# A change to a kernel

A Trainium2 kernel in Tile. Each change is traced through the code before it is run; then its result is given, and at the end why.

## The inputs

From the reference program:

~~~python
D_MODEL = 1024
BATCH = 1
SEQ = 1024
DEPTH = 1
PLE_DIM = 256
NORM_EPS = 1e-6
S5_WIDTH = 512
S5_GROUP = 16
S5_GROUPS = S5_WIDTH // S5_GROUP
S5_STATE = 64
S5_DT_MIN = 1e-3
S5_DT_MAX = 1e-1
LRU_WIDTH = 1280
LRU_HEADS = 10
LRU_HEAD_DIM = LRU_WIDTH // LRU_HEADS
LRU_C = 8.0
CONV_WIDTH = 4
IN_SPLITS = (
    S5_WIDTH,
    2 * S5_WIDTH,
    2 * S5_WIDTH + LRU_WIDTH,
    2 * S5_WIDTH + 2 * LRU_WIDTH,
    2 * S5_WIDTH + 2 * LRU_WIDTH + D_MODEL,
)
IN_COLS = 2 * S5_WIDTH + 2 * LRU_WIDTH + 2 * D_MODEL
kernel_name = 'hybrid_s5_rglru_gated_parallel'
~~~

The reference program's inputs, by name, type and shape:

~~~text
x: float32 [1, 1024, 1024]
p: float32 [1, 1, 1024, 256]
g_pre: float32 [1, 1024]
w_in: float32 [1, 1024, 5632]
s5_a_re: float32 [1, 32, 64]
s5_a_im: float32 [1, 32, 64]
s5_log_dt: float32 [1, 32]
s5_b_re: float32 [1, 32, 64, 16]
s5_b_im: float32 [1, 32, 64, 16]
s5_c_re: float32 [1, 32, 16, 64]
s5_c_im: float32 [1, 32, 16, 64]
s5_d: float32 [1, 512]
w_glu: float32 [1, 512, 1024]
w_bs: float32 [1, 512, 1024]
conv_w: float32 [1, 4, 1280]
conv_b: float32 [1, 1280]
lru_w_a: float32 [1, 10, 128, 128]
lru_b_a: float32 [1, 1280]
lru_w_x: float32 [1, 10, 128, 128]
lru_b_x: float32 [1, 1280]
lru_lambda: float32 [1, 1280]
w_bl: float32 [1, 1280, 1024]
w_out: float32 [1, 1024, 1024]
g_post: float32 [1, 1024]
w_ple: float32 [1, 256, 1024]
w_ple_gate: float32 [1, 1024, 1024]
~~~

## The kernel

This version passes the check below. Parts that the changes do not touch are left out, as marked.

~~~python
import math
from contextlib import ExitStack
import concourse.bass as bass
import concourse.tile as tile
from concourse import mybir
from concourse._compat import with_exitstack
from concourse.masks import make_identity
F32 = mybir.dt.float32
F32R = mybir.dt.float32r
I32 = mybir.dt.int32
AF = mybir.ActivationFunctionType
ALU = mybir.AluOpType
PSUM = bass.MemoryType.PSUM
DRAM = bass.MemoryType.DRAM
P = 128
NT = 1024
HT = 512
ND = 8
NS = 4
NL = 10
EPS = 1e-6
MAGIC = 12582912.0
# ... lines 23 to 25 left out
TWO_PI = (6.28125, 0.0019340515136718750, 1.2552365660667419e-06, -4.6957524e-10)
CPAR = (("g_pre", 8), ("g_post", 8), ("lam", 10), ("b_a", 10), ("b_x", 10), ("conv_b", 10), ("conv_w", 40))
SPAR = (("a_re", 16), ("a_im", 16), ("log_dt", 16), ("d_skip", 32),
        ("b_re", 256), ("b_im", 256), ("c_re", 256), ("c_im", 256))
PARTS = ("A11", "S2", "A12", "S3", "S1", "A22", "S4")
# ... lines 31 to 33 left out
    def chunk(names):
        first = len(blocks)
        blocks.extend(names)
        return (first, len(names))
    def cut(c):
        for o in range(0, c[1], 4):
            quads.append(("plain", c, o, min(4, c[1] - o)))
    def col(name, m, ks):
        return [(name, k, m) for k in ks]
    def plain(names):
        for o in range(0, len(names), 8):
            cut(chunk(names[o:o + 8]))
    def pairs(name, rows, nk, gates=None, parts=PARTS):
        h = nk // 2
        lo, hi = range(h), range(h, nk)
        c0 = chunk([b for ks in (lo, hi) for r in rows for b in col(name, r[0], ks)])
        c1 = chunk([b for ks in (lo, hi) for r in rows for b in col(name, r[1], ks)])
        for n, part in enumerate(parts):
            quads.append((part, c0, c1, 4))
            if n == 0 and gates is not None:
                plain([("w_a", gates, 0), ("w_x", gates, 0)])
# ... lines 55 to 80 left out
        for _ in range(2):
# ... lines 82 to 84 left out
BLOCKS, QUADS = weight_plan()
class Weights:
    RING = 6
    RAW = 4
    def __init__(self, ctx, tc, src):
        self.nc = tc.nc
        self.src = src
        self.rawp = ctx.enter_context(tc.tile_pool(name="wraw", bufs=self.RAW))
        self.tmp = ctx.enter_context(tc.tile_pool(name="wtmp", bufs=1))
        self.ring = ctx.enter_context(tc.tile_pool(name="wring", bufs=self.RING))
        self.raws = {}
        self.live = [[], []]
# ... lines 97 to 102 left out
    def load(self, c):
        if c[1] == 2:
            t = self.tmp.tile([P, 2 * P], F32, tag="rawg", name=f"wraw{self.loads}")
        else:
            t = self.rawp.tile([P, 8 * P], F32, tag="raw", name=f"wraw{self.loads}")
        self.loads += 1
        self.nc.sync.dma_start(t[:, :c[1] * P], self.src[:, c[0] * P:(c[0] + c[1]) * P])
        return t
    def fetch(self, upto):
        while self.fetched <= min(upto, len(QUADS) - 1):
            q = QUADS[self.fetched]
            need = 2 if q[0] == "A11" else 1 if q[0] == "plain" and q[2] == 0 else 0
            small = need == 1 and q[1][1] == 2
            live = self.live[small] = [i for i in self.live[small] if i >= len(self.done)]
            if need + len(live) > (1 if small else self.RAW):
                return
            if need:
                last = self.fetched + (6 if need == 2 else 1 if q[1][1] > 4 else 0)
                last += need == 2 and self.fetched + 1 < len(QUADS) and QUADS[self.fetched + 1][0] == "plain"
                live += [last] * need
                self.raws[self.fetched] = [self.load(c) for c in q[1:1 + need]]
            elif q[0] == "plain":
                self.raws[self.fetched] = self.raws[self.fetched - 1]
            self.fetched += 1
    def sum(self, upto):
        G = self.nc.gpsimd
        while len(self.ready) <= min(upto, len(QUADS) - 1):
            i = len(self.ready)
            self.fetch(i)
            q = QUADS[i]
            s = self.sums
            def add(name, a, b, op, into=None):
                if into is None:
                    s[name] = self.tmp.tile([P, HT], F32, tag=name, name=f"w{name}_{i}")
                else:
                    s[name] = s[into]
                G.tensor_tensor(s[name], s[a], s[b], op)
            if q[0] == "plain":
                _, c, o, n = q
                self.ready.append((self.raws[i][0][:, o * P:(o + n) * P], n))
                continue
            if q[0] == "A11":
                r0, r1 = self.raws[i]
                s.update(A11=r0[:, :HT], A12=r0[:, HT:], A21=r1[:, :HT], A22=r1[:, HT:])
            elif q[0] == "S2":
                add("S1", "A21", "A22", ALU.add)
                add("S2", "S1", "A11", ALU.subtract)
            elif q[0] == "S3":
                add("S3", "A11", "A21", ALU.subtract, "A21")
            elif q[0] == "S4":
                add("S4", "A12", "S2", ALU.subtract, "S2")
            self.ready.append((s[q[0]], 4))
    def make(self, upto):
        nc = self.nc
        while len(self.done) <= min(upto, len(QUADS) - 1):
            i = len(self.done)
            self.sum(i)
            src, n = self.ready[i]
            t = self.ring.tile([P, 2, 4, P], F32R, tag="q", name=f"wq{i}")
            hi = t[:, 0].rearrange("p b m -> p (b m)")[:, :n * P]
            lo = t[:, 1].rearrange("p b m -> p (b m)")[:, :n * P]
            nc.scalar.activation(hi, src, AF.Copy)
            nc.gpsimd.tensor_tensor(lo, src, hi.bitcast(F32), ALU.subtract)
            self.done.append(t)
    def next(self):
        self.make(self.pos)
        t = self.done[self.pos]
        n = QUADS[self.pos][3]
        self.pos += 1
        return [(t[:, 0, b, :], t[:, 1, b, :]) for b in range(n)]
    def ahead(self, held=1):
        n = self.pos + self.RING - 1 - held
        self.make(n)
        self.fetch(n + 8)
        self.sum(n + 2)
@with_exitstack
# ... lines 179 to 187 left out
):
    nc = tc.nc
    V, S, G, T = nc.vector, nc.scalar, nc.gpsimd, nc.tensor
    const = ctx.enter_context(tc.tile_pool(name="const", bufs=1))
    dram = ctx.enter_context(tc.tile_pool(name="dram", bufs=1, space=DRAM))
    pp = ctx.enter_context(tc.tile_pool(name="pp", bufs=6, space=PSUM))
    px = ctx.enter_context(tc.tile_pool(name="px", bufs=2, space=PSUM))
    W = Weights(ctx, tc, w)
    pages = ctx.enter_context(tc.tile_pool(name="pages", bufs=1))
    page_pool = {i: pages for i in range(14)}
    def page(i, name, dt=F32R):
        return page_pool[i].tile([P, 2 * NT], dt, tag=f"pg{i}", name=name)
    ple_d = dram.tile([ND, P, NT], F32, name="ple_d")
    sgl_d = dram.tile([ND, P, NT], F32, name="sgl_d")
    sgs_d = dram.tile([ND, P, NT], F32, name="sgs_d")
    sil_d = dram.tile([NS, P, NT], F32, name="sil_d")
    ms_d = dram.tile([ND, P, NT], F32, name="ms_d")
    yl_d = dram.tile([NL, P, NT], F32, name="yl_d")
    u_d = dram.tile([NS, 8, 16, 8, P], F32, name="u_d")
    y_d = dram.tile([NS, 8, 16, 8, P], F32, name="y_d")
    def cst(shape, name, value=None, dt=F32):
        t = const.tile(shape, dt, name=name)
        if value is not None:
            V.memset(t, value)
        return t
# ... lines 213 to 226 left out
    HALF = [slice(0, HT), slice(HT, NT)]
    def split(hi, lo, src, eng=None):
        S.activation(hi, src, AF.Copy)
        (eng or V).tensor_tensor(lo, src, hi.bitcast(F32), ALU.subtract)
    def three(ps, wb, xb, start, stop, more=False):
        (wh, wl), (xh, xl) = wb, xb
        T.matmul(ps, wh, xh, start=start, stop=False, skip_group_check=more)
        T.matmul(ps, wh, xl, start=False, stop=False, skip_group_check=more)
        T.matmul(ps, wl, xh, start=False, stop=stop, skip_group_check=more)
    def bank(name):
        return pp.tile([P, HT], F32, tag="pp", name=name)
    bg = []
    def tick():
        for g in list(bg):
            if next(g, bg) is bg:
                bg.remove(g)
    def drain():
        while bg:
            tick()
    def plain(nk, rhs, name, halves=(0, 1), wblocks=None):
        ps = {h: bank(f"ps_{name}_{h}") for h in halves}
        k = 0
        while k < nk:
            if wblocks is None:
                W.ahead()
            for wb in (wblocks or W.next()):
                for h in halves:
                    three(ps[h], wb, rhs(k, h), k == 0, k == nk - 1)
                k += 1
            if wblocks is None:
                tick()
        return ps
    def two(nk, rhs, name, pre=lambda k: None):
        ps = [[bank(f"ps_{name}{t}_{h}") for h in range(2)] for t in range(2)]
        for k0 in range(0, nk, 4):
            wb = W.next()
            if k0 + 4 <= nk:
                wb += W.next()
            n = len(wb) // 2
            for k in range(k0, k0 + n):
                pre(k)
                if k % 2 == 0:
                    W.ahead(2)
                for t in range(2):
                    for h in range(2):
                        three(ps[t][h], wb[t * n + k - k0], rhs(k, h), k == 0, k == nk - 1)
                tick()
        return ps
    def strassen(ops, kh, npr, pool, name, dest, done, early_12=False, post=lambda: None):
        rng = range(npr)
        def run(op, banks, start):
            W.ahead()
            q = W.next()
            for i in rng:
                for k in range(kh):
                    three(banks[i], q[i * kh + k], ops[op](k), start and k == 0, k == kh - 1, not start)
            tick()
        def banks(n):
            return [bank(f"{name}{n}{i}") for i in rng]
        xs = banks("X")
        run("B11", xs, True)
        u2 = pool if isinstance(pool, list) else [
            pool.tile([P, HT], F32, tag=f"u2{i}", name=f"{name}u2{i}", bufs=2 if npr == 1 else 1) for i in rng]
        for i in rng:
            S.activation(u2[i], xs[i], AF.Copy)
        post()
        ys = banks("Y")
        run("T2", ys, True)
        for i in rng:
            V.tensor_tensor(u2[i], u2[i], ys[i], ALU.add)
        post()
        run("B21", xs, False)
        for i in rng:
            done(i, "11", xs[i])
        post()
        mid = [("T3", banks("Z"), "21", "T4"), ("T1", banks("W"), "12", "B22")]
        if early_12:
            mid.reverse()
        c22 = [dest(i, "22") for i in rng]
        for n, (op, bs, _, _) in enumerate(mid):
            run(op, bs, True)
            for i in rng:
                V.tensor_tensor(c22[i], c22[i] if n else u2[i], bs[i], ALU.add)
                if n:
                    done(i, "22", c22[i])
            post()
        for n, (_, bs, which, op) in enumerate(mid):
            run(op, bs, False)
            for i in rng:
                c = dest(i, which)
                c = u2[i] if n and c is None else c
                V.tensor_tensor(c, u2[i], bs[i], ALU.add)
                done(i, which, c)
            post()
# ... lines 321 to 337 left out
    def tok_rstd(pool, ssq, n, name, res, diag=None):
        nch = n // P
        ps = px.tile([P, HT], F32, tag="px", name=f"pst_{name}")
        for c in range(nch):
            T.matmul(ps[:, c:c + 1], ssq[:, c * P:(c + 1) * P], ones[:, 0:1], start=True, stop=True)
        yield
        v = pool.tile([P, 4, ND], F32, tag="rs", name=f"rs_{name}")
        var, r, t, sd = (v[:, i, :nch] for i in range(4))
        V.tensor_scalar(var, ps[:, :nch], 1.0 / (ND * P), EPS, ALU.mult, ALU.add)
        S.activation(sd, var, AF.Sqrt)
        V.reciprocal(r, sd)
        V.tensor_tensor(t, r, r, ALU.mult)
        V.tensor_tensor(t, t, var, ALU.mult)
        V.tensor_scalar(t, t, -0.5, 1.5, ALU.mult, ALU.add)
        V.tensor_tensor(r, r, t, ALU.mult)
        if diag is None:
            diag = pool.tile([P, nch * P], F32, tag="diag", name=f"diag_{name}")
        diag = diag.rearrange("p (c t) -> p c t", c=nch)
        for h in range(n // HT):
            pb = px.tile([P, HT], F32, tag="px", name=f"psb_{name}_{h}")
            for c in range(4):
                cc = 4 * h + c
                (G if h else V).tensor_scalar(diag[:, cc, :], ident, r[:, cc:cc + 1], None, ALU.mult)
            yield
            for c in range(4):
                cc = 4 * h + c
                T.matmul(pb[:, c * P:(c + 1) * P], ones, diag[:, cc, :], start=True, stop=True)
            res.append(pb)
        yield
    def pexp(take, src, n):
# ... lines 368 to 374 left out
        V.tensor_scalar(si, kf, 126.0, 8388608.0, ALU.add, ALU.mult)
        sc = si.bitcast(F32)
        yield
        V.tensor_scalar(q, x0, 1.0 / math.factorial(9), None, ALU.mult)
        for d in range(8, 0, -1):
            V.scalar_tensor_tensor(q, q, 1.0 / math.factorial(d), x0, ALU.add, ALU.mult)
        yield
        V.scalar_tensor_tensor(e, q, 1.0, sc, ALU.add, ALU.mult)
        V.tensor_scalar(e, e, 2.0, None, ALU.mult)
        V.tensor_tensor(m1, q, sc, ALU.mult)
        V.tensor_scalar(q, sc, 0.5, None, ALU.subtract)
        V.tensor_tensor(m1, m1, q, ALU.add)
        V.tensor_scalar(m1, m1, 2.0, None, ALU.mult)
        return e, m1
    def quarter(t):
        return t.rearrange("p (k n) -> p k n", n=HT)
    tc.swap_default_side()
    s5x = ExitStack()
    sk = s5x.enter_context(tc.tile_pool(name="sk", bufs=1))
    pctx = ExitStack()
    pro = pctx.enter_context(tc.tile_pool(name="pro", bufs=1))
    xt = pro.tile([P, ND, NT], F32, name="xt")
    def two_rows(i, name, dt=F32):
        return page(i, name, dt).rearrange("p (k n) -> p k n", k=2)
    sdp = two_rows(9, "sdp")
    ssq = sdp[:, 0]
    pf, p_hi, p_lo = two_rows(12, "pf"), two_rows(3, "p_hi", F32R), two_rows(6, "p_lo", F32R)
    sqs = two_rows(7, "sqs")
    ple_sb = [two_rows(i, f"ple_sb{i}") for i in (4, 5, 13, 8)]
    scratch = page(2, "scratch", F32)
    NPAR = sum(n for _, n in SPAR)
    pt = scratch[:, :NPAR - 512]
    ET = mybir.EngineType
    ctx.enter_context(tc.manual_schedule(engines={ET.PE, ET.DVE, ET.Activation, ET.Pool}))
    cc = sk.tile([P, 3, 256], F32, name="cc")
    bb = sk.tile([P, 2, 256], F32, name="bb")
    dd = sk.tile([16, 32, 16], F32, name="dd")
    r8 = sk.tile([P, 16], F32, name="r8")
    sinp = sk.tile([P, 128], F32, name="sinp")
    cosp = sk.tile([P, 128], F32, name="cosp")
    pw = sk.tile([P, 2, 9, 16], F32, name="pw")
    toep = sk.tile([P, 4, P], F32, name="toep")
    tq64 = sk.tile([P, 84], F32, name="tq64")
    G.memset(toep, 0.0)
    def load_x(ks):
        for k in ks:
            nc.sync.dma_start(xt[:, k, :], x[k * P:(k + 1) * P, :])
    W.fetch(0)
    for k in range(2):
        for h in range(2):
            nc.sync.dma_start(pf[:, k, HALF[h]], p[k * P:(k + 1) * P, HALF[h]])
    nc.sync.dma_start(cp_t, cpar)
    nc.sync.dma_start(pt, spar[:, :NPAR - 512])
    W.fetch(1)
    load_x(range(0, 3))
    W.fetch(2)
    load_x(range(3, 6))
    W.fetch(3)
    load_x(range(6, 8))
    W.fetch(7)
    nc.sync.dma_start(cc[:, :2], spar[:, NPAR - 512:].rearrange("p (r n) -> p r n", r=2))
    W.make(0)
    for k in range(2):
        for h in range(2):
            split(p_hi[:, k, HALF[h]], p_lo[:, k, HALF[h]], pf[:, k, HALF[h]])
    W.make(1)
    def g16(t):
        return t.rearrange("p (i c) -> p i c", i=16)
    pw_r, pw_i = pw[:, 0], pw[:, 1]
    bb_r, bb_i = g16(bb[:, 0]), g16(bb[:, 1])
    def s5_params():
        used = [NPAR - 512]
        def take(n):
            used[0] += n
            assert used[0] <= 2 * NT
            return scratch[:, used[0] - n:used[0]]
        pv = {}
        o = 0
        for nm, n in SPAR[:-2]:
            pv[nm] = pt[:, o:o + n]
            o += n
        ex_in = take(26)
        V.tensor_copy(ex_in[:, 0:16], pv["log_dt"])
        V.scalar_tensor_tensor(ex_in[:, 16:26], cp["lam"], -1.0, cp["lam"], ALU.mult, ALU.min)
        ex1, _ = yield from pexp(take, ex_in, 26)
        dt = ex1[:, 0:16]
        el = ex1[:, 16:26]
        yield
        z, z2, lg = take(10), take(10), take(10)
        V.tensor_scalar(z, el, 2.0, None, ALU.add)
        V.reciprocal(z, z)
        V.tensor_tensor(z, z, el, ALU.mult)
        V.tensor_tensor(z2, z, z, ALU.mult)
        V.tensor_scalar(lg, z2, 1.0 / 19.0, None, ALU.mult)
# ... lines 469 to 479 left out
        V.tensor_scalar(mg_in[:, 16:32], mg_in[:, 0:16], 8.0, None, ALU.mult)
        ex2, em2 = yield from pexp(take, mg_in, 32)
        mag, em1 = ex2[:, 0:16], em2[:, 0:16]
        V.tensor_copy(r8, ex2[:, 16:32])
# ... lines 484 to 495 left out
        S.activation(sn, ph, AF.Sin, scale=0.5)
        S.activation(cs, ph, AF.Sin, scale=-0.5, bias=halfpi)
# ... lines 498 to 533 left out
        V.tensor_tensor(zr, zr, tz, ALU.add)
        V.tensor_tensor(zr, zr, den, ALU.mult)
        yield
        V.tensor_tensor(zi, ni, lr, ALU.mult)
        V.tensor_tensor(tz, nr, li, ALU.mult)
        V.tensor_tensor(zi, zi, tz, ALU.subtract)
        V.tensor_tensor(zi, zi, den, ALU.mult)
        bt = g16(take(256))
        zrb = zr.unsqueeze(2).to_broadcast([P, 16, 16])
        zib = zi.unsqueeze(2).to_broadcast([P, 16, 16])
        yield
        V.tensor_tensor(bb_r, g16(pv["b_re"]), zrb, ALU.mult)
        V.tensor_tensor(bt, g16(pv["b_im"]), zib, ALU.mult)
        V.tensor_tensor(bb_r, bb_r, bt, ALU.subtract)
        yield
        V.tensor_tensor(bb_i, g16(pv["b_im"]), zrb, ALU.mult)
        V.tensor_tensor(bt, g16(pv["b_re"]), zib, ALU.mult)
        V.tensor_tensor(bb_i, bb_i, bt, ALU.add)
        yield
        V.tensor_scalar(cc[:, 2], cc[:, 1], -1.0, None, ALU.mult)
        V.tensor_tensor(
            dd, ident[:16, :16].unsqueeze(1).to_broadcast([16, 32, 16]),
            pv["d_skip"][:16].unsqueeze(2).to_broadcast([16, 32, 16]), ALU.mult)
    prep = s5_params()
    def prep_steps(n):
        for _ in range(n):
            next(prep, None)
    prep_steps(3)
    def square(k):
        S.activation(sqs[:, k % 2] if k else ssq, xt[:, k, :], AF.Square)
        if k == ND - 1:
            for h in range(2):
                V.tensor_tensor(ssq[:, HALF[h]], ssq[:, HALF[h]], sqs[:, k % 2, HALF[h]], ALU.add)
        elif k:
            V.tensor_tensor(ssq, ssq, sqs[:, k % 2], ALU.add)
        if 0 < k < ND - 1:
            prep_steps(1)
    def ple(m, wb):
        ps = plain(2, lambda k, h: (p_hi[:, k, HALF[h]], p_lo[:, k, HALF[h]]), f"ple{m}", wblocks=wb)
        sb = ple_sb[m // 2][:, m % 2]
        for h in range(2):
            S.activation(sb[:, HALF[h]], ps[h], AF.Copy)
        nc.sync.dma_start(ple_d[m], sb)
    rb = []
    stats = tok_rstd(pro, ssq, NT, "pre", rb, sdp[:, 1])
    after = {0: (0,), 1: (1, 2), 2: (3,), 3: (4, 5), 4: (6,), 5: (7,)}
    for m in range(ND):
        if m % 2 == 0:
            wb = W.next()
        if m == ND - 1:
            next(stats)
        ple(m, wb[2 * (m % 2):2 * (m % 2) + 2])
        for k in after.get(m, ()):
            square(k)
        if m in (1, 4):
            W.make(2 + m // 4)
        if m == ND - 2:
            W.make(5)
    for _ in stats:
        pass
    hq = {n: [quarter(page(i0 + j, f"h{n}{j}")) for j in range(2)]
          for n, i0 in (("B11", 0), ("B21", 4), ("B12", 10), ("B22", 12))}
    def hplain(k, h):
        hi, lo = hq[f"B{1 + k // 4}{1 + h}"]
        return hi[:, k % 4, :], lo[:, k % 4, :]
    def h_hi(k):
        for h in range(2):
            xs = xt[:, k, HALF[h]]
            V.scalar_tensor_tensor(xs, xs, gpre[:, k:k + 1], rb[h], ALU.mult, ALU.mult)
            S.activation(hplain(k, h)[0], xs, AF.Copy)
    def h_build(k):
        if k == 0:
            h_hi(0)
        if k + 1 < ND:
            h_hi(k + 1)
        for h in range(2):
            hi, lo = hplain(k, h)
            (G if h else V).tensor_tensor(lo, xt[:, k, HALF[h]], hi.bitcast(F32), ALU.subtract)
    def u_pair(m, pre):
        ps = two(ND, hplain, f"u{m}", pre)
        for t in range(2):
            for h in range(2):
                up = pro.tile([P, 8, 64], F32, tag=f"up{h}", name=f"up{h}_{m + t}")
                S.activation(up.rearrange("p j k -> p k j"), ps[t][h].rearrange("p (k j) -> p k j", j=8), AF.Copy)
                nc.sync.dma_start(
                    u_d[m + t].rearrange("g c j k -> (g c) j k")[:, :, 64 * h:64 * h + 64], up)
    u_pair(0, h_build)
    def t_build():
        yield
        for n, i0 in (("T2", 2), ("T3", 6), ("T1", 8)):
            hops[n] = [quarter(page(i0 + j, f"h{n}{j}")) for j in range(2)]
        for k in range(4):
            E = G if k == 3 else V
            q11, q12, q21, q22 = (xt[:, 4 * (a // 2) + k, HALF[a % 2]] for a in range(4))
            E.tensor_tensor(q11, q12, q11, ALU.subtract)
            E.tensor_tensor(q12, q22, q12, ALU.subtract)
            E.tensor_tensor(q22, q22, q11, ALU.subtract)
        yield
        for n, a in (("T2", 3), ("T3", 1), ("T1", 0)):
            for k in range(4):
                split(hops[n][0][:, k, :], hops[n][1][:, k, :], xt[:, 4 * (a // 2) + k, HALF[a % 2]],
                      G if k % 2 else V)
                if k % 2:
                    yield
        hops["T4"] = [quarter(page(10 + j, f"hT4{j}")) for j in range(2)]
        for k in range(4):
            q = xt[:, 4 + k, HALF[0]]
            V.tensor_tensor(q, q, xt[:, 4 + k, HALF[1]], ALU.subtract)
            split(hops["T4"][0][:, k, :], hops["T4"][1][:, k, :], q, G if k % 2 else V)
    hops = {n: hq[n] for n in ("B11", "B21", "B22")}
    def t_after_prep():
        for _ in prep:
            next(prep, None)
            next(prep, None)
            yield
        yield from t_build()
    bg.append(t_after_prep())
    u_pair(2, lambda k: None)
    drain()
    hop = {n: (lambda k, t=t: (t[0][:, k, :], t[1][:, k, :])) for n, t in hops.items()}
    pctx.close()
    ev = s5x.enter_context(tc.tile_pool(name="ev", bufs=2))
    wk = s5x.enter_context(tc.tile_pool(name="wk", bufs=1))
    c_re, c_im, c_nim = (g16(cc[:, i]) for i in range(3))
    cosv = cosp.rearrange("p (m i) -> p m i", m=8)
    sinv = sinp.rearrange("p (m i) -> p m i", m=8)
    s5 = {}
    def s5_table(hb):
        i0 = 2 * hb
        tt = wk.tile([P, 2, 2, P], F32, tag="tt", name=f"tt{hb}", bufs=2)
        s5["tt", hb] = tt
        sa = wk.tile([P, 2, 2, 64], F32, tag="sa", name=f"sa{hb}")
        sb = wk.tile([P, 2, 2, 64], F32, tag="sb", name=f"sb{hb}")
        V.memset(tt[:, 0, :, 0:1], 1.0)
        V.memset(tt[:, 1, :, 0:1], 0.0)
        for m in range(7):
            n = 1 << m
            er = cosv[:, m + 1, i0:i0 + 2].unsqueeze(1).unsqueeze(3).to_broadcast([P, 2, 2, n])
            ei = sinv[:, m + 1, i0:i0 + 2].unsqueeze(1).unsqueeze(3).to_broadcast([P, 2, 2, n])
            src = tt[:, :, :, 0:n]
            V.tensor_tensor(sa[:, :, :, :n], src, er, ALU.mult)
            V.tensor_tensor(sb[:, :, :, :n], src, ei, ALU.mult)
            V.tensor_tensor(tt[:, 0, :, n:2 * n], sa[:, 0, :, :n], sb[:, 1, :, :n], ALU.subtract)
            V.tensor_tensor(tt[:, 1, :, n:2 * n], sa[:, 1, :, :n], sb[:, 0, :, :n], ALU.add)
            if m >= 3:
                yield
    def powers(t, hb, sl):
        return t[:, sl, 2 * hb:2 * hb + 2].rearrange("p d i -> p i d").unsqueeze(3)
    def s5_out_weights(hb):
        i0 = 2 * hb
        ca_r, ca_i = (wk.tile([P, 2, 9, 16], F32, tag=f"ca_{n}", name=f"ca_{n}{hb}", bufs=2) for n in "ri")
        s5["ca", hb] = (ca_r, ca_i)
        t9 = wk.tile([P, 4, P], F32, tag="kt", name=f"t9_{hb}").rearrange("p g m -> p (g m)")[:, :288]
        t9 = t9.rearrange("p (i d c) -> p i d c", i=2, d=9)
        pr, pi = (powers(t, hb, slice(0, 9)).to_broadcast([P, 2, 9, 16]) for t in (pw_r, pw_i))
        cr, ci, cn = (t[:, i0:i0 + 2, :].unsqueeze(2).to_broadcast([P, 2, 9, 16]) for t in (c_re, c_im, c_nim))
        G.tensor_tensor(ca_r, pr, cr, ALU.mult)
# ... lines 691 to 695 left out
    def s5_main(hb, table):
        b, i0, g0 = hb // 2, 2 * hb, 4 * (hb % 2)
        ta = wk.tile([P, 2, 2, P], F32, tag="ta", name=f"ta{hb}")
        tb = wk.tile([P, 2, 2, P], F32, tag="tb", name=f"tb{hb}")
        U = wk.tile([P, 4, P], F32, tag="U", name=f"U{hb}")
        for j in range(8):
            nc.sync.dma_start(U[16 * j:16 * j + 16], u_d[b][g0:g0 + 4, :, j, :].rearrange("g c k -> c g k"))
        tt = s5["tt", hb]
        ca_r, ca_i = s5["ca", hb]
        wt = ta.rearrange("p r i (j c) -> p r i j c", j=8)
        wu = tb[:, 0].rearrange("p i (j c) -> p i j c", j=8)
        qr, qi = (powers(t, hb, slice(7, None, -1)).to_broadcast([P, 2, 8, 16]) for t in (pw_r, pw_i))
        br, bi = (t[:, i0:i0 + 2, :].unsqueeze(2).to_broadcast([P, 2, 8, 16]) for t in (bb_r, bb_i))
        V.tensor_tensor(wt[:, 0], qr, br, ALU.mult)
# ... lines 710 to 714 left out
        dec = wk.tile([P, 2, 2, P], F32, tag="dec", name=f"dec{hb}")
# ... lines 716 to 718 left out
        ps = px.tile([P, HT], F32, tag="px", name=f"pwin{hb}")
# ... lines 720 to 723 left out
        win = wk.tile([P, 2, 2, P], F32, tag="win", name=f"win{hb}")
        S.activation(win.rearrange("p r i n -> p (r i n)"), ps, AF.Copy)
        yield
        kt = wk.tile([P, 4, P], F32, tag="kt", name=f"kt{hb}")[:16]
        for g2 in range(2):
            ps = px.tile([P, HT], F32, tag="px", name=f"pkt{hb}_{g2}")
            rows = slice(64 * g2, 64 * g2 + 64)
            for i in range(2):
                for n, (bt_, ct_) in enumerate(((bb_r, ca_r), (bb_i, ca_i))):
                    T.matmul(ps[:16, i * P:(i + 1) * P], bt_[rows, i0 + i, :],
                             ct_[rows, i, 0:8, :].rearrange("p d c -> p (d c)"), start=n == 0, stop=n == 1)
            S.activation(kt[:, g2::2, :], ps[:16, :2 * P].rearrange("p (g m) -> p g m", g=2), AF.Copy)
        V.tensor_tensor(kt[:, :, 0:16], kt[:, :, 0:16], dd[:, 4 * hb:4 * hb + 4, :], ALU.add)
        for j in range(8):
            nc.sync.dma_start(toep[16 * j:16 * j + 16, :, 16 * j:P], kt[:, :, 0:P - 16 * j])
        yield
        pin = px.tile([P, 2, 2, P], F32, tag="px", name=f"pin{hb}")
        for i in range(2):
            for g2 in range(2):
                cols = slice(64 * g2, 64 * g2 + 64)
                for r in range(2):
                    T.matmul(pin[cols, r, i, :], win[:, r, i, cols], U[:, 2 * i + g2, :],
                             start=True, stop=True)
        next(table, None)
        yield
        q = wk.tile([P, 2, 2, P], F32, tag="q", name=f"q{hb}")
# ... lines 750 to 759 left out
        V.tensor_tensor_scan(qf, dec.rearrange("p r i k -> p (r i k)"), qf, 0.0, ALU.mult, ALU.add)
        next(table, None)
        e = P - 1
        V.tensor_tensor(ta, q, cosb, ALU.mult)
# ... lines 764 to 767 left out
        yield
        next(table, None)
        ysb = wk.tile([P, 4, P], F32, tag="kt", name=f"ysb{hb}")
        for g2 in range(2):
            ps = px.tile([P, HT], F32, tag="px", name=f"py{hb}_{g2}")
            rows = slice(64 * g2, 64 * g2 + 64)
            for i in range(2):
                gl = 2 * i + g2
                o_ = ps[:, i * P:(i + 1) * P]
                T.matmul(o_, toep[:, gl, :], U[:, gl, :], start=True, stop=False)
                for r, ct_ in enumerate((ca_r, ca_i)):
                    T.matmul(o_, ct_[rows, i, 1:9, :].rearrange("p d c -> p (d c)"), q[rows, r, i, :],
                             start=False, stop=r == 1)
            S.activation(ysb[:, g2::2, :], ps[:, :2 * P].rearrange("p (g k) -> p g k", g=2), AF.Gelu_apprx_tanh)
        for j in range(8):
            nc.sync.dma_start(y_d[b][g0:g0 + 4, :, j, :].rearrange("g c k -> c g k"), ysb[16 * j:16 * j + 16])
        for _ in table:
            pass
    def s5_all():
        yield from s5_table(0)
        s5_out_weights(0)
        yield
        for hb in range(8):
            table = s5_table(hb + 1) if hb < 7 else iter(())
            yield from s5_main(hb, table)
    def ev_tile(name):
        return ev.tile([P, HT], F32, tag="c", name=name, bufs=4)
    def light(wm, m, dst, silu, pool, tmp):
        def dest(i, which):
            return tmp(f"c{which}_{wm}")
        def done(i, which, c):
            row, h = m + int(which[0]) - 1, int(which[1]) - 1
            t = c
            if which == "11" or silu:
                t = tmp(f"sg{which}_{wm}")
            S.activation(t, c, AF.Sigmoid)
            if silu:
                V.tensor_tensor(t, t, c, ALU.mult)
            nc.sync.dma_start(dst[row][:, HALF[h]], t)
        strassen(hop, 4, 1, pool, f"L{wm}", dest, done)
    bg.append(s5_all())
    for m in range(0, ND, 2):
        light(36 + m, m, sgl_d, False, ev, ev_tile)
    for m in range(0, ND, 2):
        light(28 + m, m, sgs_d, False, ev, ev_tile)
    light(4, 0, sil_d, True, ev, ev_tile)
    drain()
    s5x.close()
    lctx = ExitStack()
    l1 = lctx.enter_context(tc.tile_pool(name="l1", bufs=1))
    def lru_pair(m):
        xp = l1.tile([P, NT + 3], F32, tag="xp", name=f"xp{m}")
        c = l1.tile([P, NT], F32, tag="c", name=f"c{m}", bufs=2)
        g = l1.tile([P, NT], F32, tag="g", name=f"g{m}", bufs=2)
        V.memset(xp[:, 0:3], 0.0)
        w_ = [conv_w[:, 4 * m + j:4 * m + j + 1] for j in range(4)]
        def taps(h, js):
            cs = c[:, HALF[h]]
            for j in js:
                xs = xp[:, h * HT + j:h * HT + j + HT]
                if j == 3:
                    V.tensor_scalar(cs, xs, w_[3], conv_b[:, m:m + 1], ALU.mult, ALU.add)
                else:
                    V.scalar_tensor_tensor(cs, xs, w_[j], cs, ALU.mult, ALU.add)
        def dest(i, which):
            if which == "12":
                return xp[:, 3 + HT:]
            return g[:, HALF[int(which[1]) - 1]]
        def done(i, which, v):
            if which == "11":
                S.activation(xp[:, 3:3 + HT], v, AF.Copy)
                bg.append(lru_rest(m, taps, c, g))
            elif which == "12":
                taps(1, (3, 0, 1, 2))
        strassen(hop, 4, 1, l1, f"R{m}", dest, done, True)
    def lru_rest(m, taps, c, g):
# ... lines 844 to 847 left out
        chl = [l1.tile([P, 2, HT], F32R, tag=f"chl{h}", name=f"chl{m}{h}") for h in range(2)]
        split(chl[0][:, 0], chl[0][:, 1], c[:, HALF[0]])
        yield
        yield
        r = l1.tile([P, NT], F32, tag="r", name=f"r{m}")
        i = l1.tile([P, NT], F32, tag="i", name=f"i{m}")
        wb = W.next()
        def gates(h):
            for t, b, bias in ((r, wb[0], b_a), (i, wb[1], b_x)):
                ps = px.tile([P, HT], F32, tag="px", name=f"pg{m}{h}")
                three(ps, b, (chl[h][:, 0], chl[h][:, 1]), True, True)
                S.activation(t[:, HALF[h]], ps, AF.Sigmoid, bias=bias[:, m:m + 1])
        gates(0)
        split(chl[1][:, 0], chl[1][:, 1], c[:, HALF[1]])
        yield
        ta = l1.tile([P, NT], F32, tag="ta", name=f"lta{m}")
        sq = l1.tile([P, NT], F32, tag="sq", name=f"sq{m}")
        gates(1)
        S.activation(sq, g, AF.Sigmoid)
        yield
        S.activation(ta, r, AF.Tanh, scale=sp8[:, m:m + 1])
        V.tensor_tensor(i, i, c, ALU.mult)
        V.tensor_tensor(g, g, sq, ALU.mult)
        yield
        S.activation(r, r, AF.Exp, scale=nsp8[:, m:m + 1])
        yield
        S.activation(sq, r, AF.Square)
        yield
        V.scalar_tensor_tensor(ta, sq, 1.0, ta, ALU.add, ALU.mult)
        S.activation(ta, ta, AF.Sqrt)
        V.tensor_tensor(i, i, ta, ALU.mult)
        V.tensor_tensor_scan(sq, r, i, 0.0, ALU.mult, ALU.add)
        for _ in range(3 if m < NL - 1 else 1):
            yield
        V.tensor_tensor(g, sq, g, ALU.mult)
        nc.sync.dma_start(yl_d[m], g)
    for m in range(NL):
        lru_pair(m)
    def op_pages(names, idx):
        t = {n: page(i, f"{names}{n}").rearrange("p (s k n) -> p s k n", s=2, k=2)
             for n, i in zip(("B11", "T2", "B21", "T3", "T1", "T4", "B22"), idx)}
        return t, {n: (lambda k, v=v: (v[:, 0, k, :], v[:, 1, k, :])) for n, v in t.items()}
    gops = {}
    gel = []
    def gel_load():
        for i in range(2):
            gel.append(page(i, f"gel{i}", F32).rearrange("p (k j c) -> p k j c", k=2, j=8))
        for b in range(NS):
            nc.sync.dma_start(gel[b // 2][:, b % 2], y_d[b].rearrange("g c j k -> (g c) j k"))
    yl = [None] * NL
    def yl_page(m):
        t = page(2 + m, f"yl{m}", F32).rearrange("p (s n) -> p s n", s=2)
        nc.sync.dma_start(t[:, 1], yl_d[m])
        yl[m] = t.bitcast(F32R)
        return t
    def yl_split(m, t):
        if m in (6, 8):
            S.activation(yl[m][:, 0], t[:, 1], AF.Copy)
        else:
            V.tensor_copy(yl[m][:, 0], t[:, 1])
        (G if m in (2,) else V).tensor_tensor(yl[m][:, 1], t[:, 1], t[:, 0], ALU.subtract)
    def yl_make():
        ts = []
        for pages_, splits in ((0, 0), (2, 0), (4, 0), (6, 1), (8, 2), (9, 3), (10, 4), (10, 7), (10, 8), (10, 10)):
            while len(ts) < pages_:
                ts.append(yl_page(len(ts)))
            if splits == 4:
                gel_load()
            while yl_done[0] < splits:
                yl_split(yl_done[0], ts[yl_done[0]])
                yl_done[0] += 1
            yield
    yl_done = [0]
    ylg = yl_make()
    bg.append(ylg)
    spare = []
    for tag, nb in (("xp", 1), ("c", 2)):
        t = l1.tile([P, NT + 3 if tag == "xp" else NT], F32, tag=tag, name=f"spare_{tag}", bufs=nb)
        spare += [t[:, HALF[0]], t[:, HALF[1]]]
    def spare_tile(name):
        spare.append(spare.pop(0))
        return spare[-1]
    light(6, 2, sil_d, True, l1, spare_tile)
    for gen in [g for g in bg if g is not ylg]:
        for _ in gen:
            pass
        bg.remove(gen)
    lctx.close()
    rp = ctx.enter_context(tc.tile_pool(name="rp", bufs=1))
    page_pool.update({i: rp for i in (14, 15, 16, 17, 18)})
    hctx = ExitStack()
    h2 = hctx.enter_context(tc.tile_pool(name="h2", bufs=1))
    def gel_build():
        while ylg in bg:
            yield
        gt, gop = op_pages("ge", range(12, 19))
        gops.update(gop)
        gq = [gel[a // 2][:, :, :, 64 * (a % 2):64 * (a % 2) + 64].rearrange("p k j c -> p k c j")
              for a in range(4)]
        yield from build_ops(
            gq, {n: [v[:, s].rearrange("p k (c j) -> p k c j", j=8) for s in range(2)] for n, v in gt.items()},
            lambda: V)
    def ylr(k, h):
        return yl[k][:, 0, HALF[h]], yl[k][:, 1, HALF[h]]
    def bl(ds):
        gs = {}
        for d in ds:
            for h in range(2):
                gs[d, h] = h2.tile([P, HT], F32, tag=f"g{d % 2}{h}", name=f"blg{d}{h}")
                nc.sync.dma_start(gs[d, h], sgl_d[d][:, HALF[h]])
        ps = two(NL, ylr, "bl") if len(ds) > 1 else [plain(NL, ylr, f"bl{ds[0]}")]
        for t, d in enumerate(ds):
            for h in range(2):
                V.tensor_tensor(gs[d, h], gs[d, h], ps[t][h], ALU.mult)
                nc.sync.dma_start(ms_d[d][:, HALF[h]], gs[d, h])
    bg.append(gel_build())
    bl((0, 1))
    bl((2,))
    drain()
    ysf = [page(i, f"ysf{i}", F32).rearrange("p (k n) -> p k n", k=2) for i in range(2)]
    for js, kk in (((0, 2), 0), ((1, 3), 1)):
        for i in range(2):
            nc.sync.dma_start(ysf[i][:, kk, :], sil_d[js[i]])
    et = quarter(page(11, "et", F32))
    ec = [h2.tile([P, HT], F32, tag=f"g0{i}", name=f"ec{i}") for i in range(2)]
    def glu(kk):
        def dest(i, which):
            return {"12": None, "22": ec[i], "21": et[:, 2 + i, :]}[which]
        def done(i, which, v):
            y = ysf[i][:, kk, HALF[int(which[1]) - 1]]
            if which[0] == "1":
                t = et[:, 2 + i, :]
                S.activation(t, v, AF.Sigmoid)
                V.tensor_tensor(y, y, t, ALU.mult)
            if which == "21":
                V.tensor_tensor(y, y, v, ALU.mult)
            elif which == "12":
                V.tensor_tensor(y, y, ec[i], ALU.mult)
        strassen(gops, 2, 2, [et[:, i, :] for i in range(2)], f"E{kk}", dest, done)
# ... lines 987 to 989 left out
    def ys_build():
        t = yl_page(NL - 1)
        yield
        yl_split(NL - 1, t)
        for kk in range(2):
            yield from build_ops([ysf[a // 2][:, kk, HALF[a % 2]] for a in range(4)],
                                 {n: [v[:, s, kk, :] for s in range(2)] for n, v in yt.items()}, lambda: V)
    bg.append(ys_build())
    for d in range(3, ND):
        bl((d,))
    drain()
    mpg = ((3, 4, 5, 6), (7, 8, 9, 10))
    def quads8(idx, name):
        t = [[quarter(page(idx[2 * s + q], f"{name}{s}{q}")) for q in range(2)] for s in range(2)]
        return lambda s, k: t[s][k // 4][:, k % 4, :]
    mt = [quads8(mpg[h], f"mg{h}") for h in range(2)]
    gsp = [quarter(page(i, f"gsp{i}", F32)) for i in (0, 11)]
    mlp = quarter(page(1, "mlp", F32))
    ftp = quarter(page(2, "ftp", F32))
    slot = [0, 0]
    todo, late, mls = [], [], []
    def prefetch():
        while len(mls) < min(len(todo), 3):
            _, _, row, h = todo[len(mls)]
            slot[1] += 1
            ml = mlp[:, slot[1] % 4, :]
            nc.sync.dma_start(ml, ms_d[row][:, HALF[h]])
            mls.append(ml)
    def merge(n):
        for _ in range(min(n, len(todo))):
            g, v, row, h = todo.pop(0)
            ml = mls.pop(0)
            prefetch()
            if v is not None:
                V.tensor_tensor(g, g, v, ALU.mult)
            (G if row % 4 == 1 else V).tensor_tensor(g, g, ml, ALU.add)
            S.activation(mt[h](0, row), g, AF.Copy)
            late.append((mt[h](1, row), g, mt[h](0, row).bitcast(F32)))
            if len(late) > 1:
                V.tensor_tensor(*late.pop(0), ALU.subtract)
    for d in range(0, ND, 4):
        def dest(i, which, d=d):
            return None if which == "12" else ftp[:, 2 * int(which[1]) - 2 + i, :]
        def done(i, which, v, d=d):
            row, h = d + 2 * i + int(which[0]) - 1, int(which[1]) - 1
            n = slot[0] = slot[0] + 1
            g = gsp[n // 4 % 2][:, n % 4, :]
            nc.sync.dma_start(g, sgs_d[row][:, HALF[h]])
            if which == "11":
                V.tensor_tensor(g, g, v, ALU.mult)
                v = None
            todo.append((g, v, row, h))
            prefetch()
        u2 = [h2.tile([P, HT], F32, tag=f"g{d // 4}{i}", name=f"Fu{i}{d}") for i in range(2)]
        strassen(yop, 2, 2, u2, f"F{d}", dest, done, post=lambda: merge(1 + len(todo) // 4))
    def merge_rest():
        while todo:
            merge(2)
            yield
        while late:
            V.tensor_tensor(*late.pop(0), ALU.subtract)
        load_x()
    bg.append(merge_rest())
    x1p = []
    def load_x():
        for i in (11, 12, 13, 14):
            x1p.append(page(i, f"x1{i}", F32).rearrange("p (k n) -> p k n", k=2))
        for k in range(ND):
            nc.sync.dma_start(x1p[k // 2][:, k % 2], x[k * P:(k + 1) * P, :])
    def x1(k, h):
        return x1p[k // 2][:, k % 2, HALF[h]]
    plp, sbp, sqp = (quarter(page(i, n, F32)) for i, n in ((0, "plp"), (1, "sbp"), (2, "sqp")))
    def out_half(h):
        mix = [quarter(page(15 + 2 * h + q, f"mix{h}{q}", F32)) for q in range(2)]
        ssq = sqp[:, h, :]
# ... lines 1065 to 1085 left out
    x1hl = {}
    def post_half(h, mix, ssq):
        out_ = []
        yield from tok_rstd(po, ssq, HT, f"post{h}", out_)
        rb = out_[0]
        x1hl[h] = hl = quads8(mpg[h], f"x1hl{h}")
        for k in range(ND):
            mk = mix[k // 4][:, k % 4, :]
            V.tensor_tensor(mk, mk, rb, ALU.mult)
            V.scalar_tensor_tensor(x1(k, h), mk, gpost[:, k:k + 1], x1(k, h), ALU.mult, ALU.add)
            split(hl(0, k), hl(1, k), x1(k, h))
            yield
    def gate_half(h, hl):
        for m in range(ND):
            pl = plp[:, m % 4, :]
            nc.sync.dma_start(pl, ple_d[m][:, HALF[h]])
            ps = plain(ND, lambda k, _: (hl(0, k), hl(1, k)), f"pg{h}{m}", (h,))[h]
            sb = sbp[:, m % 4, :]
            S.activation(sb, ps, AF.Sigmoid)
            V.tensor_tensor(sb, sb, pl, ALU.mult)
            V.tensor_tensor(sb, sb, x1(m, h), ALU.add)
            nc.sync.dma_start(out[m * P:(m + 1) * P, HALF[h]], sb)
# ... lines 1108 to 1110 left out
    po = ctx.enter_context(tc.tile_pool(name="po", bufs=1))
# ... lines 1112 to 1118 left out
def kernel(**inputs):
# ... lines 1120 to 1123 left out
    def cols(v):
        return v.reshape(-1, P).T
# ... lines 1126 to 1131 left out
    def states(v):
        return v.reshape(16, P).T
    def chans(v):
        return v.reshape(16, P, 16).transpose(1, 0, 2).reshape(P, 256)
    v = {
# ... lines 1137 to 1146 left out
        "d_skip": np.tile(a["s5_d"][0].reshape(32, 16).T, (8, 1)),
# ... lines 1148 to 1161 left out
    aps = [
        nc.dram_tensor(n, t.shape, mybir.dt.from_np(t.dtype), kind="ExternalInput").ap()
        for n, t in arrays.items()
    ]
    aps.append(nc.dram_tensor("out_t", (NT, NT), F32, kind="ExternalOutput").ap())
# ... lines 1167 to 1171 left out
~~~

## The check

Each version is built for the chip and then run in the instruction-level simulator with its race detector on. The run must end, and the outputs must be finite and agree with the reference within bounds. A version can fail by a data race, a semaphore race, a deadlock, NaN or inf, wrong values, a read of memory that it has not written, or a refusal by the build. The simulator fills memory that was never written with NaN and refuses most reads of bytes that still belong to an earlier tile. Tile gives a tile its slot at its first write; tiles of one tag take their slots in the order in which the code first writes them, while other ready work may be reordered; a deadlock over slots is found when the kernel is built. The race detector takes semaphore waits and drains, with what follows from them, as order. Queue order serves between TensorE's matmuls and transposes, except in the row-tile case below; on another engine it does not order a compute instruction's write after an earlier compute instruction's read, whatever the distance. It also counts as data races, when nothing orders them, two engines on one PSUM bank and 32-partition quadrant, reads included; two matmuls from different row tiles of one tiling mode into one bank and quadrant; and two Pool instructions in which different Q7 cores both read or both write the same 16 partitions, the cores being counted from each operand's start partition. A wait on an engine's compute instruction covers its earlier compute instructions. Most reads of SBUF or PSUM bytes last written under another tensor's name are refused, padding included.

## Change 1, to the kernel above

~~~diff
--- before.py
+++ after.py
@@ -399,7 +399,7 @@
     sdp = two_rows(9, "sdp")
     ssq = sdp[:, 0]
     pf, p_hi, p_lo = two_rows(12, "pf"), two_rows(3, "p_hi", F32R), two_rows(6, "p_lo", F32R)
-    sqs = two_rows(7, "sqs")
+    sqs = [two_rows(i, f"sqs{i}") for i in (0, 1)]
     ple_sb = [two_rows(i, f"ple_sb{i}") for i in (4, 5, 13, 8)]
     scratch = page(2, "scratch", F32)
     NPAR = sum(n for _, n in SPAR)
@@ -431,13 +431,13 @@
     load_x(range(3, 6))
     W.fetch(3)
     load_x(range(6, 8))
-    W.fetch(7)
     nc.sync.dma_start(cc[:, :2], spar[:, NPAR - 512:].rearrange("p (r n) -> p r n", r=2))
     W.make(0)
     for k in range(2):
         for h in range(2):
             split(p_hi[:, k, HALF[h]], p_lo[:, k, HALF[h]], pf[:, k, HALF[h]])
     W.make(1)
+    W.fetch(7)
     def g16(t):
         return t.rearrange("p (i c) -> p i c", i=16)
     pw_r, pw_i = pw[:, 0], pw[:, 1]
@@ -558,16 +558,14 @@
     def prep_steps(n):
         for _ in range(n):
             next(prep, None)
-    prep_steps(3)
+    prep_steps(5)
     def square(k):
-        S.activation(sqs[:, k % 2] if k else ssq, xt[:, k, :], AF.Square)
-        if k == ND - 1:
-            for h in range(2):
-                V.tensor_tensor(ssq[:, HALF[h]], ssq[:, HALF[h]], sqs[:, k % 2, HALF[h]], ALU.add)
-        elif k:
-            V.tensor_tensor(ssq, ssq, sqs[:, k % 2], ALU.add)
-        if 0 < k < ND - 1:
-            prep_steps(1)
+        sq = sqs[k % 2][:, k // 2 % 2] if k else ssq
+        S.activation(sq, xt[:, k, :], AF.Square)
+        if k:
+            for h in range(2) if k == ND - 1 else (slice(None),):
+                s = HALF[h] if k == ND - 1 else h
+                V.tensor_tensor(ssq[:, s], ssq[:, s], sq[:, s], ALU.add)
     def ple(m, wb):
         ps = plain(2, lambda k, h: (p_hi[:, k, HALF[h]], p_lo[:, k, HALF[h]]), f"ple{m}", wblocks=wb)
         sb = ple_sb[m // 2][:, m % 2]
@@ -576,7 +574,7 @@
         nc.sync.dma_start(ple_d[m], sb)
     rb = []
     stats = tok_rstd(pro, ssq, NT, "pre", rb, sdp[:, 1])
-    after = {0: (0,), 1: (1, 2), 2: (3,), 3: (4, 5), 4: (6,), 5: (7,)}
+    after = {0: (0,), 1: (1, 2), 2: (3,), 3: (4,), 4: (5, 6), 5: (7,)}
     for m in range(ND):
         if m % 2 == 0:
             wb = W.next()
@@ -585,9 +583,9 @@
         ple(m, wb[2 * (m % 2):2 * (m % 2) + 2])
         for k in after.get(m, ()):
             square(k)
-        if m in (1, 4):
-            W.make(2 + m // 4)
-        if m == ND - 2:
+        if m in (1, 3):
+            W.make(2 + m // 3)
+        if m == ND - 1:
             W.make(5)
     for _ in stats:
         pass
@@ -606,23 +604,28 @@
             h_hi(0)
         if k + 1 < ND:
             h_hi(k + 1)
+        prep_steps(1)
         for h in range(2):
             hi, lo = hplain(k, h)
             (G if h else V).tensor_tensor(lo, xt[:, k, HALF[h]], hi.bitcast(F32), ALU.subtract)
-    def u_pair(m, pre):
-        ps = two(ND, hplain, f"u{m}", pre)
-        for t in range(2):
-            for h in range(2):
-                up = pro.tile([P, 8, 64], F32, tag=f"up{h}", name=f"up{h}_{m + t}")
-                S.activation(up.rearrange("p j k -> p k j"), ps[t][h].rearrange("p (k j) -> p k j", j=8), AF.Copy)
-                nc.sync.dma_start(
-                    u_d[m + t].rearrange("g c j k -> (g c) j k")[:, :, 64 * h:64 * h + 64], up)
-    u_pair(0, h_build)
+    def u_out(m, ps, tile):
+        for h in range(2):
+            up = tile(h).rearrange("p (j k) -> p j k", j=8)
+            S.activation(up.rearrange("p j k -> p k j"), ps[h].rearrange("p (k j) -> p k j", j=8), AF.Copy)
+            nc.sync.dma_start(
+                u_d[m].rearrange("g c j k -> (g c) j k")[:, :, 64 * h:64 * h + 64], up)
+    ups = quarter(page(9, "ups", F32))
+    for t, ps in enumerate(two(ND, hplain, "u0", h_build)):
+        u_out(t, ps, lambda h: ups[:, 2 * t + h, :])
     def t_build():
-        yield
+        for _ in range(3):
+            prep_steps(3)
+            yield
+        for _ in prep:
+            pass
         for n, i0 in (("T2", 2), ("T3", 6), ("T1", 8)):
             hops[n] = [quarter(page(i0 + j, f"h{n}{j}")) for j in range(2)]
-        for k in range(4):
+        for k in (3, 0, 1, 2):
             E = G if k == 3 else V
             q11, q12, q21, q22 = (xt[:, 4 * (a // 2) + k, HALF[a % 2]] for a in range(4))
             E.tensor_tensor(q11, q12, q11, ALU.subtract)
@@ -633,22 +636,16 @@
             for k in range(4):
                 split(hops[n][0][:, k, :], hops[n][1][:, k, :], xt[:, 4 * (a // 2) + k, HALF[a % 2]],
                       G if k % 2 else V)
-                if k % 2:
-                    yield
+            yield
         hops["T4"] = [quarter(page(10 + j, f"hT4{j}")) for j in range(2)]
         for k in range(4):
             q = xt[:, 4 + k, HALF[0]]
             V.tensor_tensor(q, q, xt[:, 4 + k, HALF[1]], ALU.subtract)
             split(hops["T4"][0][:, k, :], hops["T4"][1][:, k, :], q, G if k % 2 else V)
     hops = {n: hq[n] for n in ("B11", "B21", "B22")}
-    def t_after_prep():
-        for _ in prep:
-            next(prep, None)
-            next(prep, None)
-            yield
-        yield from t_build()
-    bg.append(t_after_prep())
-    u_pair(2, lambda k: None)
+    bg.append(t_build())
+    u2, u3 = two(ND, hplain, "u2")
+    u_out(2, u2, lambda h: pro.tile([P, HT], F32, tag=f"up{h}", name=f"up{h}"))
     drain()
     hop = {n: (lambda k, t=t: (t[0][:, k, :], t[1][:, k, :])) for n, t in hops.items()}
     pctx.close()
@@ -805,6 +802,10 @@
                 V.tensor_tensor(t, t, c, ALU.mult)
             nc.sync.dma_start(dst[row][:, HALF[h]], t)
         strassen(hop, 4, 1, pool, f"L{wm}", dest, done)
+    def u_last():
+        u_out(3, u3, lambda h: ev_tile(f"up3{h}"))
+        yield
+    bg.append(u_last())
     bg.append(s5_all())
     for m in range(0, ND, 2):
         light(36 + m, m, sgl_d, False, ev, ev_tile)
~~~

### Trace

1. Hunks, in order.
   - `sqs` becomes two pages, tags pg0 and pg1, where it was pg7.
   - `W.fetch(7)` moves behind the `cc` load, the splits and `W.make(1)`.
   - `prep_steps(3)` becomes 5. `square` picks its buffer from four rows and no longer steps `prep`.
   - The `after` map changes. `W.make` of quads 3 and 5 moves to m=3 and m=7.
   - `h_build` steps `prep` once per k. `u_pair` becomes `u_out`, with `ups` on tag pg9.
   - `t_build` absorbs the prep tail, visits k as 3,0,1,2 and yields once per operand.
   - u3's two banks are evacuated by `u_last` into `ev` tag "c", after `pctx.close()`.

2. `sqs` indices come from `sqs[k % 2][:, k // 2 % 2]`, [P, 1024] each. k=1 gives page 1 row 0, k=2 page 0 row 1, k=3 page 1 row 1, k=4 page 0 row 0, k=5 page 1 row 0, k=6 page 0 row 1, k=7 page 1 row 1. The only reuse is row 0 of page 1 at k=5. V's read at k=1 is recorded by Tile, so the ACT write waits for it. k=0 writes `ssq` directly and k=1..7 are added. The `for` expression parses as one conditional: for k<7 `s` is `slice(None)`, for k=7 the two halves. The sum is complete and each row is written by ACT before V reads it.

3. Do pages 0 and 1 clash? Their next tile is hB110/hB111, first written in `h_hi(0)`, after every `square` in program order. Page 7 is now unwritten until T3. No tile is read after its successor is written.

4. The `after` map is {0:0; 1:1,2; 2:3; 3:4; 4:5,6; 5:7}, so all eight are done before m=7, where `next(stats)` issues the matmuls over `ssq`. Nothing is missing.

5. Weight bookkeeping. Lines of `weight_plan` are left out, but the consumers take quads 0..3 for ple, then four for u0 and four for u2. With chunks of 4 blocks for ple, fetch(0), (1), (2), (3) give live=[0,1,2,3]. Formerly fetch(7) found all four raw slots live and loaded nothing. Now two quads are done, the filter leaves [2,3], and q4 and q6 make [2,3,5,7]. `fetched` is 8 now, where it was 4 before, and at most four raw slots are in use. The DMAs behind it wait for nothing later.

6. Is any quad used before it is made, or ring space exceeded? `W.make(2)` comes at m=1. At m=3 the argument is 2+3//3=3, before quad 2 is taken at m=4. At m=7 quads 4 and 5 are made, filling slots 0..5 of RING=6. In `two`, both `W.next()` give pos=6, and `ahead(2)` makes up to 9. Quads 6..9 replace quads 0..3, whose matmuls are already issued. At k0=4, pos=8 and n=11: quads 10 and 11 replace 4 and 5, whose matmuls for k=0..3 are issued. There is no circular wait.

7. `prep` progress. Who needs its results early? `scratch` is on page 2, and T2 takes page 2 only after `for _ in prep: pass`. `sinp`, `cosp`, `pw`, `bb`, `cc[:, 2]` and `dd` are first read in `s5_all`. `sp8` belongs to the LRU part. Stepping inside `h_build` puts V/ACT work beside reads of `rb` in px. Parts of `s5_params` and `pexp` are left out; the printed lines touch neither px nor PE, so the printed code shows no wait of V on a held px bank.

8. `ups` on page 9. The earlier tile is `sdp`, whose last readers are the stats matmuls, the last on `sdp[:, 1]` as `diag`. `for _ in stats: pass` puts them all before `ups`. `quarter` gives [P, 4, 512]. t=0,1 and h=0,1 choose quarters 0..3, and the lambda is called while `t` is current. `"p (j k) -> p j k"` with j=8 gives 8×64, the old `up` shape. The write is ACT from PSUM in F32, which is legal. u_d rows 0 and 1 are written as before.

9. Ticks in the second `two`, one after the matmuls of each k. k=0,1,2: three prep steps each. k=3: rest of prep, the tile calls for T2, T3 and T1, and the differences. k=4: T2. k=5: T3. k=6: T1. k=7: T4.
   Does T4 on pages 10,11 overwrite B12 too early? `hplain` names B12 only for k<4, h=1, and those matmuls precede tick k=7 by several trips. The same holds of any faster `prep`, since three yields are fixed and the splits follow the fourth tick.
   T1's second tile is page 9. Its first write at k=6 waits for the `ups` DMAs, whose producers are ACT copies issued before u2. It closes.

10. In-place differences. Each k touches only its own four quarters of `xt`. The last readers of the old values are the `lo` subtractions of `h_build(7)`, all before u2. k=3 on G comes first, with all operands at partition 0, so each Q7 core keeps its own 16 partitions. T4 still computes q21 minus the new q22, after the T2 split of q22. Values match.

11. PSUM. pp has 6 slots. u0 takes four. u2's `two` takes the remaining two plus two freed by `u_out(0)`, which ACT issues before u2. After `u_out(2)` u3 holds two. The first strassen `run("B11", xs, True)` needs one of the four others, and its tick then runs `u_last`, ahead of S.activation(u2, xs) and of bank Y. PE never waits on an evacuation queued behind its own result.

12. `u_last` order. It is appended before `s5_all`, so its first `next` runs `u_out(3, ...)` on the first tick. Then it yields, and the second tick removes it. u_d[3] is read at hb=6 and 7 (`b = hb // 2`), long after, and Tile tracks the DRAM tile. The code between shows no earlier read.

13. Tag "c" of `ev`, bufs=4. First writes go up30, up31, sg11, c22, c21, c12. The c22 tile is called after the sg11 write, and up30/up31 leave when their DMAs end. c22 lives across T3 and T1 with no other "c" first written meanwhile. The memory was `pro`'s. Its last accessors, the T4 splits and the up0/up1 DMAs of u_out(2), are all issued before `pctx.close()`, so the writes wait on earlier work only. No pool grows: `up` is still 2 KiB per tag.

14. Names: `u2, u3` in the outer body are shadowed by strassen's local `u2`. `u3` is not rebound before `u_last` runs. `hops` is read after `drain()`, with T4 present.

15. Weighing: no fault is found. The riskiest new access is u3's PSUM banks held past `pctx.close()` and drained into fresh `ev` tiles. It is closed by `bg.append(u_last())` preceding `bg.append(s5_all())`, with six pp slots. Next is T4 over B12, closed by the tick count. The remaining doubt is in unseen `s5_params` lines. The forecast is that it passes.

Verdict before the run: it passes the check (chance of passing: 88 in 100).

### Result

The version passed the check.

## Why change 1 passed

A near version deadlocked:

~~~text
DeadlockException: Deadlock detected!
Tile wraw33_3313 (needed by I-3314, InstDMACopy from kernel.py::109) is waiting for a slot of tag 'rawg' of pool 'wtmp' (bufs=1); all of that tag's slots are held by wraw30_3142.
Tile wraw12_945 (needed by I-946, InstDMACopy from kernel.py::109) is waiting for a slot of tag 'raw' of pool 'wraw' (bufs=4); all of that tag's slots are held by wraw10_570, wraw11_572, wraw8_455, wraw9_457.
Tile up2_865 (needed by I-866, InstActivation from kernel.py::617) is waiting for a slot of tag 'pg8' of pool 'pages' (bufs=1); all of that tag's slots are held by hT10_759.
[cut]
~~~

From that version to this one:

~~~diff
--- before.py
+++ after.py
@@ -609,14 +609,13 @@
             hi, lo = hplain(k, h)
             (G if h else V).tensor_tensor(lo, xt[:, k, HALF[h]], hi.bitcast(F32), ALU.subtract)
-    def u_pair(m, pre):
-        ps = two(ND, hplain, f"u{m}", pre)
-        ups = quarter(page(9 - m // 2, f"up{m}", F32))
-        for t in range(2):
-            for h in range(2):
-                up = ups[:, 2 * t + h].rearrange("p (j k) -> p j k", j=8)
-                S.activation(up.rearrange("p j k -> p k j"), ps[t][h].rearrange("p (k j) -> p k j", j=8), AF.Copy)
-                nc.sync.dma_start(
-                    u_d[m + t].rearrange("g c j k -> (g c) j k")[:, :, 64 * h:64 * h + 64], up)
-    u_pair(0, h_build)
+    def u_out(m, ps, tile):
+        for h in range(2):
+            up = tile(h).rearrange("p (j k) -> p j k", j=8)
+            S.activation(up.rearrange("p j k -> p k j"), ps[h].rearrange("p (k j) -> p k j", j=8), AF.Copy)
+            nc.sync.dma_start(
+                u_d[m].rearrange("g c j k -> (g c) j k")[:, :, 64 * h:64 * h + 64], up)
+    ups = quarter(page(9, "ups", F32))
+    for t, ps in enumerate(two(ND, hplain, "u0", h_build)):
+        u_out(t, ps, lambda h: ups[:, 2 * t + h, :])
     def t_build():
         for _ in range(3):
@@ -646,5 +645,6 @@
     hops = {n: hq[n] for n in ("B11", "B21", "B22")}
     bg.append(t_build())
-    u_pair(2, lambda k: None)
+    u2, u3 = two(ND, hplain, "u2")
+    u_out(2, u2, lambda h: pro.tile([P, HT], F32, tag=f"up{h}", name=f"up{h}"))
     drain()
     hop = {n: (lambda k, t=t: (t[0][:, k, :], t[1][:, k, :])) for n, t in hops.items()}
@@ -803,4 +803,8 @@
             nc.sync.dma_start(dst[row][:, HALF[h]], t)
         strassen(hop, 4, 1, pool, f"L{wm}", dest, done)
+    def u_last():
+        u_out(3, u3, lambda h: ev_tile(f"up3{h}"))
+        yield
+    bg.append(u_last())
     bg.append(s5_all())
     for m in range(0, ND, 2):
~~~

The delicate place is where the second pair's sums go. The generator queued by `bg.append(t_build())` is stepped by the ticks inside `two(ND, hplain, "u2")`. By the tick at k=6 it has written T1 on pages 8 and 9 (`("T1", 8)`), and T1's last readers are in the strassen calls that follow.

The near version put the evacuation on `page(9 - m // 2, f"up{m}", F32)`, page 8 for m=2, written after those ticks. Its message names this: `up2_865` waits for 'pg8', held by `hT10_759`. ACT is in `manual_schedule`, so that copy stands before the `AF.Copy` that makes later weights and before `S.activation(u2[i], xs[i], AF.Copy)`. T1's matmuls need both, so page 8 is never released. The `raw` and `rawg` waits are likely consequences.

Here u2 goes to `pro.tile(... tag=f"up{h}" ...)`, and u3 stays in PSUM until `u_last` copies it to `ev_tile`. Neither waits on a T operand. Two held banks leave four of six `pp` slots, so `run("B11", xs, True)` gets its bank, and its `tick()` runs `u_last` before the copy of `xs`. The first pair may use page 9, because `ups` is written before T1's second tile. The deciding rule, one slot per page tag held until its readers finish, comes from the code and the message.

On a chip. No chip run of this version is shown, and a pass in the simulator leaves that open.

The trace in hindsight. Steps 9, 11 and 13 decided it: `ups` precedes T1 on page 9, u3's two banks leave four of six, and tag "c" turns over. The trace did not ask what a page for the second pair would have done.

Step 2 is false: "The only reuse is row 0 of page 1 at k=5". There are three reuses: that one, page 0 row 1 at k=6 (after k=2) and page 1 row 1 at k=7 (after k=3). Each is covered by Tile's dependency on V's earlier read, so the conclusion stands.

Step 3 is false in one detail: `h_hi(0)` first writes only hB110 on page 0. hB111 on page 1 is first written by the `lo` subtraction in `h_build(0)`, which is also after every `square`, so its conclusion stands too.

Steps 5 to 7 rested partly on left-out lines of `weight_plan`, `s5_params` and `pexp`. The pass settles for the simulator that no hidden prep step or weight slot blocks this order.

To carry over. When an evacuation is moved onto a single-slot page tag, list which tile of that tag is first written before it, background generators included, and check that this tile's last use does not itself need the evacuation or, where `manual_schedule` fixes the engine's order, anything behind it on the same engine.
